# A change to a kernel

A Trainium2 kernel in raw Bass. Each change is traced through the code before it is run; then its result is given, and at the end why.

## The inputs

From the reference program:

~~~python
D_MODEL = 1024
BATCH = 1
SEQ = 256
DEPTH = 1
DEC_BATCH = 1
DEC_SEQ = 64
PAST_LEN = 128
CHUNK = 64
QBLOCK = 128
GLA_HEADS = 4
GLA_DK = D_MODEL // 8
GLA_DV = D_MODEL // 4
GLA_LOW_RANK = 16
GLA_TAU = 16.0
SB_HEADS = 16
SB_DH = D_MODEL // SB_HEADS
N_GROUPS = 4
EXPERTS_PER_GROUP = 8
N_EXPERTS = N_GROUPS * EXPERTS_PER_GROUP
TOP_K_IN_GROUP = 2
EXPERT_FF = D_MODEL // 2
DEEPNORM_ALPHA = (2.0 * DEPTH) ** 0.25
DEEPNORM_BETA = (8.0 * DEPTH) ** -0.25
LN_EPS = 1e-5
GLA_QK = GLA_HEADS * GLA_DK
GLA_V = GLA_HEADS * GLA_DV
SB_W = SB_HEADS * SB_DH
IN_SPLITS = (GLA_QK, GLA_QK, GLA_V, GLA_V, GLA_LOW_RANK, SB_W, SB_W, SB_W, D_MODEL, D_MODEL)
IN_WIDTH = sum(IN_SPLITS)
IN_OFFSETS = tuple(int(o) for o in np.cumsum(IN_SPLITS)[:-1])
kernel_name = "streaming_gla_stickbreak_hmoe"
~~~

The reference program's inputs, by name, type and shape:

~~~text
x_prompt: float32 [1, 256, 1024]
x_sample: float32 [1, 64, 1024]
cache_sb_k: float32 [1, 1, 128, 16, 64]
cache_sb_v: float32 [1, 1, 128, 16, 64]
state_gla: float32 [1, 1, 4, 128, 256]
c_prompt: float32 [1, 1024]
c_sample: float32 [1, 1024]
w_cond: float32 [1, 1024, 6144]
b_cond: float32 [1, 6144]
w_in: float32 [1, 1024, 8208]
w_gla_a2: float32 [1, 16, 512]
b_gla_a: float32 [1, 512]
gla_norm_g: float32 [1, 4, 256]
w_branch_a: float32 [1, 1024, 1024]
w_branch_b: float32 [1, 1024, 1024]
w_out: float32 [1, 1024, 1024]
ln1_g: float32 [1, 1024]
ln1_b: float32 [1, 1024]
w_group: float32 [1, 1024, 4]
b_group: float32 [1, 4]
w_router: float32 [1, 1024, 32]
b_router: float32 [1, 32]
w_exp_gate: float32 [1, 32, 1024, 512]
w_exp_up: float32 [1, 32, 1024, 512]
w_exp_down: float32 [1, 32, 512, 1024]
ln2_g: float32 [1, 1024]
ln2_b: float32 [1, 1024]
~~~

## The kernel

This version passes the check below. Parts that the changes do not touch are left out, as marked.

~~~python
from contextlib import ExitStack
import concourse.bass as bass
from concourse import mybir
F32 = mybir.dt.float32
BF16 = mybir.dt.bfloat16
I32 = mybir.dt.int32
ALU = mybir.AluOpType
ACT = mybir.ActivationFunctionType
AXX = mybir.AxisListType.X
P = 128
D = 1024
KT = D // P
SEQ, DSEQ, PAST = 256, 64, 128
T = SEQ + DSEQ
TR = (128, 128, 64)
TC = (slice(0, 128), slice(128, 256), slice(256, 320))
GH, DK, DV = 4, 128, 256
SH, SD = 16, 64
RANK = 16
NG, EPG = 4, 8
E = NG * EPG
# ... lines 22 to 24 left out
ALPHA = 2.0 ** 0.25
# ... lines 26 to 29 left out
SLOTS = 64
EXTRA = (2 * T) // SLOTS
ROUNDS = -(-T // SLOTS) - 1
CB = 512
CW = KT * CB
# ... lines 35 to 40 stand in the diff
        chunks.append((matrix, col))
        return len(chunks) - 1
# ... lines 43 to 75 left out
GROUPS, DENSE = projection_groups()
ND = len(DENSE)
# ... lines 78 to 82 left out
def build(nc, a, out):
    ctx = ExitStack()
    with ctx:
        def sb(name, shape, dt=F32, stack=ctx):
            return stack.enter_context(nc.sbuf_tensor(name, shape, dt))
        def sem(name):
            return ctx.enter_context(nc.semaphore(name))
        ident = sb("ident", [P, P])
        ones = sb("ones", [P, P])
        neg_tri = sb("neg_tri", [P, P])
        neg_ones = sb("neg_ones", [P, P])
        tri_strict = sb("tri_strict", [P, P])
# ... lines 95 to 104 left out
        q_iota = sb("q_iota", [P, 2])
        x_iota = sb("x_iota", [P, EXTRA])
        cols = sb("cols", [P, 72])
        silu_c = sb("silu_c", [P, KT, 32])
        mod = sb("mod", [P, 6 * KT, 2])
        total = sb("total", [P, GH])
        eps_col = sb("eps_col", [P, 1])
        stats = sb("stats", [P, 12, 12])
        mv = sb("mv", [P, 12, 2])
        rstd = sb("rstd", [P, 12])
        wts = sb("wts", [P, 2, 3])
        ring = [sb(f"ring{i}", [P, CW]) for i in range(DENSE_RING)]
# ... lines 117 to 126 left out
        s0 = sb("s0", [P, GH, DV], F32, s1)
# ... lines 128 to 133 left out
        cv = sb("cv", [P, D], F32, s1)
# ... lines 135 to 144 left out
        rows = ab[0][:, 0:P]
        xt = vb
        xn = on
        ck = wgt
# ... lines 149 to 156 left out
        merged = sb("merged", [P, KT, T], F32, s2)
        kbtok = sb("kbtok", [P, 3, D], F32, s2)
# ... lines 159 to 184 stand in the diff
        plan_f = sb("plan_f", [1, 2 * EXTRA + 1])
        plan_i = sb("plan_i", [1, 2 * EXTRA + 1], I32)
        first_slot = sb("first_slot", [P, EXTRA])
        onehot = sb("onehot", [P, 3, SLOTS])
# ... lines 189 to 208 stand in the diff
            pe_passed pool_passed""".split()
        S = {n: sem(n) for n in names}
        chunk_in = [sem(f"chunk_in{i}") for i in range(RING)]
        class Chain:
            def __init__(self, eng, s):
                self.eng, self.s, self.n = eng, s, 0
            def add(self, ins):
                self.n += 1
                return ins.then_inc(self.s, 1)
            def done(self):
                self.eng.wait_ge(self.s, self.n)
        def consumed(i):
            return S["proj_ready"], max(n for n, g in enumerate(GROUPS) if g[3] == i) + 1
# ... lines 222 to 227 stand in the diff
        SRC = {"cond": a["w_cond"][0], "in": a["w_in"][0], "ba": a["w_branch_a"][0], "bb": a["w_branch_b"][0],
# ... lines 229 to 231 left out
        def _(sp):
            def expert_chunk(e, q, slot):
                s = chunk_in[slot]
                dst = ring[slot]
                if q < 2:
                    w = (a["w_exp_gate"], a["w_exp_up"])[q][0]
                    src = w[bass.ds(e, 1)].rearrange("e (k p) n -> p (e k) n", p=P)
                    sp.dma_start(dst[:, :].rearrange("p (k n) -> p k n", k=KT), src).then_inc(s, 16)
# ... lines 240 to 269 stand in the diff
                with sp.Fori(0, n_over) as i:
                    e = sp.value_load(plan_i[0:1, bass.ds(i, 1)], min_val=0, max_val=E - 1)
                    for q in range(3):
                        sp.wait_ge(S[USED[q]], i + E)
# ... lines 274 to 278 left out
        def _(pool):
# ... lines 280 to 329 left out
            for j in range(ROUNDS):
                ch.done()
                lo, hi = E * j, E * j + E
# ... lines 333 to 351 left out
            pool.dma_start(x1[:, 0:2, :], a["x_prompt"][0].rearrange("(t p) d -> p t d", p=P)).then_inc(S["x1_in"], 16)
# ... lines 353 to 360 stand in the diff
            pool.dma_start(ln1[:, 0, :], a["ln1_g"][0].partition_broadcast(P)).then_inc(S["vecs_in"], 16)
            pool.dma_start(ln1[:, 1, :], a["ln1_b"][0].partition_broadcast(P)).then_inc(S["vecs_in"], 16)
# ... lines 363 to 369 left out
            scatter(0, 0, 0)
# ... lines 371 to 376 stand in the diff
            with pool.If(n_over > 0):
# ... lines 378 to 382 left out
            with pool.Else():
# ... lines 384 to 414 stand in the diff
            def take(name, i):
# ... lines 416 to 419 left out
                if name == "cr":
                    ins = X.activation(crow[:, :], src[:, 0:P], ACT.Copy)
                elif name == "ct":
                    ins = X.activation(mod[:, 4 * i:4 * i + 4, :], src[:, 0:P].rearrange("p (m c) -> p m c", c=32)[:, :, 0:2],
                                       ACT.Copy)
                elif name == "lra":
                    ins = X.activation(lraT[0:RANK, :], src[0:RANK, 0:T], ACT.Copy)
                elif name == "qa":
                    ins = X.activation(qa[:, i, :], src[:, 0:T], ACT.Copy, scale=DK ** -0.5)
                elif name == "qb":
                    ins = X.activation(qb[:, i, :], src[:, 0:T], ACT.Copy, scale=SD ** -0.5)
                elif name == "ka":
                    ins = X.activation(ka[:, i, :], src[:, 0:T], ACT.Copy)
                elif name == "kb":
                    ins = X.activation(kb[:, i, 0:T], src[:, 0:T], ACT.Copy)
                elif name in ("va", "vb"):
                    dst = va if name == "va" else vb
                    c, t = divmod(i, 3)
                    ins = X.activation(dst[0:TR[t], t, c * CB:c * CB + CB], src[0:TR[t], :], ACT.Copy)
                else:
                    dst = {"ga": ga, "gta": gta, "gtb": gtb}[name]
                    ins = X.activation(dst[:, i, :], src[:, 0:T], ACT.Copy)
                ins.then_inc(S["taken_act"], 1)
# ... lines 443 to 446 left out
                    take("ct", c)
# ... lines 448 to 459 stand in the diff
                act.wait_ge(S["xn_t"], k + 1)
                for g_, c in ((0, slice(0, SEQ)), (1, slice(SEQ, T))):
                    last = X.activation(hT[:, k, c], bank[3 + k % 2][:, c], ACT.Identity, bias=mod[:, k, g_:g_ + 1],
                                        scale=mod[:, KT + k, g_:g_ + 1])
# ... lines 464 to 505 left out
            for p in range(2):
                act.wait_ge(S["st_ready"], p + 3)
# ... lines 508 to 514 stand in the diff
                if h >= 2:
# ... lines 516 to 520 left out
                X.activation(b[:, :], b[:, :], ACT.Ln, bias=1.0).then_inc(S["l_ready"], 1)
            def weights(h):
                act.wait_ge(S["rest_ready"], h + 1)
                X.activation(wgt[h % 2][:, :], bank[5 + h % 3][:, :], ACT.Exp).then_inc(S["w_ready"], 1)
            gates = [(n, i) for n in ("ga", "gta", "gtb") for i in range(8)]
            done = 0
# ... lines 527 to 538 left out
            for src in (gta, gtb):
                ch.add(X.activation(src[:, :, :], src[:, :, :], ACT.Sigmoid))
            X.activation(ga[:, :, :], ga[:, :, :], ACT.Silu).then_inc(S["sig_ready"], 1)
# ... lines 542 to 550 stand in the diff
            X.activation(r1[:, 5, :], r1[:, 4, :], ACT.Exp).then_inc(S["ex_out"], 1)
            def rows_of(n):
                act.wait_ge(S["gather_ps"], n + 1)
                X.activation(xrow[:, :], bank[0][:, :], ACT.Copy).then_inc(S["xrow_ready"], 1)
            def silu(n):
                act.wait_ge(S["gu_ps"], n + 1)
                X.activation(gs[SLOTS:P, :], bank[1][0:SLOTS, :], ACT.Silu).then_inc(S["gs_ready"], 1)
            def rows_out(n, b, before):
                act.wait_ge(S["down_ps"], n + 1)
# ... lines 560 to 562 left out
            def step(n, b, before):
                silu(n)
                rows_of(n + 1)
                rows_out(n, b, before)
# ... lines 567 to 575 left out
            act.wait_ge(S["plan_ready"], 1)
            n_over = act.value_load(plan_i[0:1, 2 * EXTRA:2 * EXTRA + 1], min_val=0, max_val=EXTRA)
            with act.If(n_over > 0):
# ... lines 579 to 581 left out
                    rows_out(i + E, 0, i + E // 2)
# ... lines 583 to 590 stand in the diff
                act.dma_start(dst, x1[0:TR[t], t, :]).then_inc(S["stored"], 16)
            act.wait_ge(S["stored"], 16 * 5)
        @block.tensor
        def _(pe):
            mm = nc.tensor.matmul
            cur = [0]
            def chunk():
                i = cur[0]
                pe.wait_ge(chunk_in[i % DENSE_RING], dense_use(i))
# ... lines 600 to 611 left out
            def close(ins):
                g[0] += 1
                ins.then_inc(S["proj_ready"], 1)
# ... lines 615 to 801 left out
            done = 0
# ... lines 803 to 825 left out
            for j in range(KT):
# ... lines 827 to 831 left out
                for t in range(3):
                    n = TR[t]
                    last = nc.tensor.transpose(b[:, TC[t]], on[0:n, t, j * P:j * P + P], ident[0:n, 0:n])
                last.then_inc(S["on_t"], 1)
# ... lines 836 to 841 stand in the diff
            for i in range(8):
                feat(i, merged)
            for n in range(6):
# ... lines 845 to 847 left out
                if n >= 3:
                    pe.wait_ge(S["gm_added"], n - 2)
# ... lines 850 to 879 stand in the diff
                    pe.wait_ge(S["hb_ready"], n - 2)
# ... lines 881 to 902 stand in the diff
                    m = TR[t]
# ... lines 904 to 919 left out
            def gate_up(n, s, turn):
                pe.wait_ge(S["xg_ready"], n + 1)
                pe.wait_ge(chunk_in[s], turn(s))
                pe.wait_ge(chunk_in[s + 1], turn(s + 1))
                for k in range(KT):
                    for q in range(2):
                        last = mm(bank[1][64 * q:64 * q + 64, :], xg[:, k % 4, k // 4, :],
                                  ring[s + q][:, k * FF:k * FF + FF], start=(k == 0), stop=(k == KT - 1),
                                  skip_group_check=True)
                last.then_inc(S["gu_ps"], 1)
# ... lines 930 to 937 left out
            def down(n, s, turn):
                pe.wait_ge(S["he_ready"], n + 1)
                pe.wait_ge(chunk_in[s + 2], turn(s + 2))
                if not isinstance(n, int) or n:
                    pe.wait_ge(S["ys_ready"], n)
                for f in range(FT):
                    for c in range(2):
                        last = mm(bank[3][64 * c:64 * c + 64, :], he[:, f, :],
                                  ring[s + 2][:, f * D + c * CB:f * D + c * CB + CB], start=(f == 0),
                                  stop=(f == FT - 1), skip_group_check=True)
                last.then_inc(S["down_ps"], 1)
            def step(e, s, use):
                gate_up(e, s, use)
                gather(e + 1)
# ... lines 952 to 970 stand in the diff
                    use = lambda s: i * 16 + expert_use(s, len(range(0, E, 3)))
# ... lines 972 to 980 left out
        def _(dve):
            V = nc.vector
            ch = Chain(dve, S["dve_chain"])
            def tile_stats(i0, src, n):
                for c in range(2):
# ... lines 986 to 991 stand in the diff
                last = tile_stats(t, xt[0:TR[t], t, :], TR[t])
# ... lines 993 to 999 stand in the diff
                                ALU.mult).then_inc(S["xn_ready"], 1)
            def take_mod(first, n):
# ... lines 1002 to 1007 left out
                V.tensor_scalar(mod[:, s:s + 8, :], mod[:, s:s + 8, :], 1.0, None, ALU.add).then_inc(S["mod_ready"], 1)
# ... lines 1009 to 1095 left out
            for n in range(6):
# ... lines 1097 to 1100 left out
                for h in range(2):
                    ins = V.bn_stats(stats[0:m, 4 * t + 2 * p + h, 0:6], bank[5 + n % 3][0:m, h * DV:h * DV + DV])
# ... lines 1103 to 1111 left out
            V.tensor_tensor(mv[:, :, 1], mv[:, :, 1], mv[:, :, 0], ALU.add).then_inc(S["nrm_sum"], 1)
# ... lines 1113 to 1122 left out
            dve.wait_ge(S["ck_ready"], 2)
            for i in range(SH + 2):
# ... lines 1125 to 1131 stand in the diff
                        v = on[0:m, t, h * DV:h * DV + DV]
                        last = V.tensor_scalar(v, v, rstd[0:m, n:n + 1], None, ALU.mult)
# ... lines 1134 to 1136 left out
            for n in range(6):
                t, c = divmod(n, 2)
                dve.wait_ge(S["kb_t"], n + 1)
                V.tensor_copy(kbtok[0:TR[t], t, c * 512:c * 512 + 512], bank[5 + n % 3][0:TR[t], :]).then_inc(S["kb_tok"], 1)
            dve.wait_ge(S["taken_act"], taken_count(group_index("ct", 11), "act"))
            take_mod(16, 32)
            dve.wait_ge(S["sig_ready"], 1)
            for j in range(KT):
# ... lines 1145 to 1153 stand in the diff
                n = g0 + 8 + j
                dve.wait_ge(S["proj_ready"], n + 1)
                V.tensor_tensor(gtb[:, j, :], bank[n % PROJ_BANKS][:, 0:T], gtb[:, j, :], ALU.mult).then_inc(S["taken_dve"], 1)
            dve.wait_ge(S["mod_ready"], 2)
            for j in range(KT):
# ... lines 1159 to 1162 left out
                    dve.wait_ge(S["merged_ready"], KT)
                V.tensor_scalar(gmT[:, j, 0:SEQ], src[:, 0:SEQ], mod[:, 16 + j, 0:1], None, ALU.mult)
# ... lines 1165 to 1231 stand in the diff
                ch.done()
            gl, el = lg[:, :, 0:NG], lg[:, :, NG:NG + E]
# ... lines 1234 to 1242 left out
            V.tensor_tensor(r4[0][:, :, :], gl, wide(r1[:, 0, :], NG), ALU.subtract).then_inc(S["ex_in"], 1)
# ... lines 1244 to 1253 left out
            V.tensor_tensor(r1[:, 4, :], r1[:, 2, :], r1[:, 1, :], ALU.subtract).then_inc(S["ex_in"], 1)
# ... lines 1255 to 1259 left out
            last.then_inc(S["rank_in"], 1)
            dve.wait_ge(S["ex_out"], 2)
            op(V.tensor_reduce(r1[:, 6, :], r4[1][:, :, :], AXX, ALU.add))
            op(V.tensor_scalar(r1[:, 7, :], r1[:, 5, :], 1.0, None, ALU.add))
            op(V.tensor_tensor(r1[:, 8, :], r1[:, 6, :], r1[:, 7, :], ALU.mult))
            op(V.reciprocal(wts[:, 0, :], r1[:, 8, :]))
# ... lines 1266 to 1284 stand in the diff
                V.tensor_copy(vcol[:, :], val[:, :, bass.ds(e, 1)].rearrange("p t e -> p (t e)"))\
# ... lines 1286 to 1289 left out
                else:
                    V.tensor_scalar(pcol[:, :], src, shift, None, ALU.subtract).then_inc(S["pcol_ready"], 1)
# ... lines 1292 to 1301 left out
            def gated(n):
                dve.wait_ge(S["gs_ready"], n + 1)
                V.tensor_tensor(gs[0:SLOTS, :], gs[SLOTS:P, :], bank[1][SLOTS:P, :], ALU.mult).then_inc(S["hrow_ready"], 1)
# ... lines 1305 to 1307 left out
            def step(n, r):
                one_hots(n + 1, n + 1, None)
# ... lines 1310 to 1317 stand in the diff
            with dve.Fori(0, (E - 3) // 6) as it:
                for r in range(2, 8):
                    dve.wait_ge(S[f"scattered{r % 2}"], it * 48 + 16 * (r // 2))
# ... lines 1321 to 1338 left out
            for t in range(3):
# ... lines 1340 to 1342 left out
                op(V.tensor_scalar(y1, y1, wts[0:m, 0, t:t + 1], None, ALU.mult))
# ... lines 1344 to 1354 stand in the diff
_OUTS = [("y_prompt", (1, SEQ, D)), ("y_sample", (1, DSEQ, D)), ("sb_k_prompt", (1, 1, SEQ, SH, SD)),
         ("sb_v_prompt", (1, 1, SEQ, SH, SD)), ("gla_state_prompt", (1, 1, GH, DK, DV)),
# ... lines 1357 to 1373 left out
~~~

## The check

Each version is built for the chip and then run in the instruction-level simulator with its race detector on. The run must end, and the outputs must be finite and agree with the reference within bounds. A version can fail by a data race, a semaphore race, a deadlock, NaN or inf, wrong values, a read of memory that it has not written, or a refusal by the build. The simulator fills memory that was never written with NaN and refuses most reads of bytes that still belong to an earlier tile.

## Change 1, to the kernel above

~~~diff
--- before.py
+++ after.py
@@ -35,6 +35,7 @@
 DENSE_RING = 3
 RING = 9
 LEVELS = 8
+NORM_ORDER = (0, 1, 3, 2, 4, 5)
 def projection_groups():
     groups, chunks = [], []
     def chunk(matrix, col):
@@ -159,26 +160,26 @@
         s2.close()
         s3 = ExitStack()
         h2T = sb("h2T", [P, KT, T], F32, s3)
-        ln1 = sb("ln1", [P, 2, D], F32, s3)
         gmT = sb("gmT", [P, KT, T], F32, s3)
-        x2n = sb("x2n", [P, 3, D], F32, s3)
         s3.close()
         ring += [sb(f"ring{i}", [P, CW]) for i in range(DENSE_RING, RING)]
         x1 = sb("x1", [P, 3, D])
         hf = sb("hf", [P, 3, D])
+        x2n = hf
         gf_rows = sb("gf_rows", [P, 2, D])
-        diag = sb("diag", [P, P])
+        ones_b = sb("ones_b", [P, P], BF16)
+        tri_b = sb("tri_b", [P, P], BF16)
         w_route = sb("w_route", [P, KT, NG + E])
-        b_route = sb("b_route", [1, NG + E])
+        b_route = sb("b_route", [NG + E, 1])
         lg = sb("lg", [P, 3, NG + E])
         r4 = [sb(f"r4_{i}", [P, 3, NG]) for i in range(4)]
         r32 = [sb(f"r32_{i}", [P, 3, E]) for i in range(3)]
         r1 = sb("r1", [P, 16, 3])
         oh2 = sb("oh2", [P, 3, E])
-        chosen = sb("chosen", [P, 3, E])
+        chosen = sb("chosen", [P, 3, E], BF16)
         pos = sb("pos", [P, 3, E])
         val = sb("val", [P, 3, E])
-        rep = sb("rep", [P, 3, ROUNDS, E])
+        rep = sb("rep", [P, 3, ROUNDS, E], BF16)
         q_rep = sb("q_rep", [P, P])
         flags = sb("flags", [P, 4])
         pick = sb("pick", [P, EXTRA])
@@ -189,20 +190,25 @@
         pcol = sb("pcol", [P, 3])
         vcol = sb("vcol", [P, 3])
         sidx = [sb(f"sidx{i}", [P, 1], I32) for i in range(3)]
+        s4 = ExitStack()
+        ln1 = sb("ln1", [P, 2, D], F32, s4)
+        s4.close()
         xrow = sb("xrow", [P, CB])
         xg = sb("xg", [P, 4, 2, SLOTS])
         gs = sb("gs", [P, FF])
+        ystage = [sb(f"ystage{i}", [P, CB]) for i in range(2)]
         he = sb("he", [P, FT, SLOTS])
-        ystage = [sb(f"ystage{i}", [P, CB]) for i in range(2)]
-        comb = [ring[6 + t // 2][:, (t % 2) * 2 * D:(t % 2 + 1) * 2 * D] for t in range(3)]
-        ln2 = ring[8][:, 0:2 * D].rearrange("p (a d) -> p a d", a=2)
+        diag = ystage[1]
+        lgT = xrow[0:NG + E, 0:T]
+        comb = [ring[3 + t // 2][:, (t % 2) * 2 * D:(t % 2 + 1) * 2 * D] for t in range(3)]
+        ln2 = ring[5][:, 0:2 * D].rearrange("p (a d) -> p a d", a=2)
         ybuf = nc.dram_tensor("expert_rows", [4 * T, CB], F32, kind="Internal").ap()
         bank = [ctx.enter_context(nc.psum_tensor(f"bank{i}", [P, 512], F32)) for i in range(8)]
         names = """const_ready rows_in x_in lra_in misc_in vecs_in x1_in cols_t silu_ready mod_ready xn_ready xn_t h_dve h_act proj_ready taken_act taken_dve xla_ps la_ready b_ps b_ready
             dec_ready exp_ready pd_ready lev_ps lev_taken lev_added kd_ready ke_ready ke_t ket_ready
             st_ps st_ready qe_ready go_ps go_ready ck_t ck_ready z_ready l_ready sp_ready rest_ready w_ready
             o_ready o_taken kb_t kb_tok on_ready on_t oa_ready sig_ready merged_ready gm_t gm_added
-            norm_ready norm_t h2_ready lg_ps lg_ready ex_in ex_out rank_in rank_ps pos_ready hb_t hb_ready
+            norm_ready norm_t h2_dve h2_act lgt_ps lgt_ready lg_ps lg_ready ex_in ex_out rank_in rank_ps pos_ready hb_t hb_ready
             flag_ready xr_ps pick_ready plan_ps plan_ready gfr_in gfr_ps gf_ready onehot_ready gather_ps xrow_ready
             xg_t xg_ready gu_ps gs_ready hrow_ready he_t he_ready down_ps ys_ready scattered0 scattered1 comb_in0 comb_in1 comb_in2
             vcol_ready pcol_ready fin_ready stored act_chain dve_chain pool_chain gla_stored rstd_ready nrm_sum
@@ -222,6 +228,8 @@
         USED = ("gu_ps", "gu_ps", "down_ps")
         def dense_use(i):
             return 16 * (i // DENSE_RING + 1)
+        def base(e):
+            return 3 * (-e % 3)
         def expert_use(s, turn):
             before = len(range(s, ND, DENSE_RING)) if s < DENSE_RING else 0
             return 16 * (before + turn + 1)
@@ -240,30 +248,39 @@
                 else:
                     src = a["w_exp_down"][0][bass.ds(e, 1)].rearrange("e (k p) n -> p (e k) n", p=P)
                     sp.dma_start(dst[:, :].rearrange("p (k n) -> p k n", k=FT), src).then_inc(s, 16)
+            sp.dma_start(rows[0:8, :], a["c_prompt"].rearrange("a (k p) -> (a k) p", p=P)).then_inc(S["rows_in"], 16)
+            sp.dma_start(rows[8:16, :], a["c_sample"].rearrange("a (k p) -> (a k) p", p=P)).then_inc(S["rows_in"], 16)
+            sp.dma_start(rows[16:64, :], a["b_cond"].rearrange("a (k p) -> (a k) p", p=P)).then_inc(S["rows_in"], 16)
+            sp.dma_start(rows[64:72, :], a["gla_norm_g"].rearrange("a h (j p) -> (a h j) p", p=P)).then_inc(S["rows_in"], 16)
             for i, (name, c0) in enumerate(DENSE):
                 if i >= DENSE_RING:
                     sp.wait_ge(*consumed(i - DENSE_RING))
                 src = SRC[name].rearrange("(k p) n -> p k n", p=P)[:, :, c0:c0 + CB]
                 sp.dma_start(ring[i % DENSE_RING][:, :].rearrange("p (k n) -> p k n", k=KT), src)\
                   .then_inc(chunk_in[i % DENSE_RING], 16)
-            for m in range(RING):
-                if m < DENSE_RING:
-                    last = max(range(m, ND, DENSE_RING))
-                    sp.wait_ge(*consumed(last))
-                elif m == DENSE_RING:
-                    sp.wait_ge(S["hb_ready"], 6)
-                    sp.wait_ge(S["lg_ready"], 3)
-                    sp.wait_ge(S["stored"], 32)
-                expert_chunk(m // 3, m % 3, m)
+            sp.wait_ge(*consumed(DENSE.index(("bb", CB))))
+            expert_chunk(1, 1, 7)
+            expert_chunk(1, 2, 8)
+            for q in range(3):
+                sp.wait_ge(*consumed(max(range(q, ND, DENSE_RING))))
+                expert_chunk(0, q, q)
+            sp.wait_ge(S["stored"], 32)
+            sp.wait_ge(*consumed(ND - 1))
+            expert_chunk(1, 0, 6)
+            sp.wait_ge(S["gm_t"], 6)
+            expert_chunk(2, 1, 4)
+            expert_chunk(2, 2, 5)
+            sp.wait_ge(S["hb_t"], 6)
+            expert_chunk(2, 0, 3)
             with sp.Fori(0, E // 3 - 1) as it:
                 for r in range(3):
                     for q in range(3):
                         sp.wait_ge(S[USED[q]], it * 3 + (r + 1))
-                        expert_chunk(it * 3 + (3 + r), q, 3 * r + q)
+                        expert_chunk(it * 3 + (3 + r), q, base(r) + q)
             for e in (30, 31):
                 for q in range(3):
                     sp.wait_ge(S[USED[q]], e - 2)
-                    expert_chunk(e, q, (3 * e + q) % RING)
+                    expert_chunk(e, q, base(e) + q)
             sp.wait_ge(S["plan_ready"], 1)
             n_over = sp.value_load(plan_i[0:1, 2 * EXTRA:2 * EXTRA + 1], min_val=0, max_val=EXTRA)
             with sp.If(n_over > 0):
@@ -353,8 +370,8 @@
             pool.dma_start(x1[0:64, 2, :], a["x_sample"][0]).then_inc(S["x1_in"], 16)
             pool.dma_start(w_route[:, :, 0:NG], a["w_group"][0].rearrange("(k p) n -> p k n", p=P)).then_inc(S["x1_in"], 16)
             pool.dma_start(w_route[:, :, NG:NG + E], a["w_router"][0].rearrange("(k p) n -> p k n", p=P)).then_inc(S["x1_in"], 16)
-            pool.dma_start(b_route[:, 0:NG], a["b_group"]).then_inc(S["x1_in"], 16)
-            pool.dma_start(b_route[:, NG:NG + E], a["b_router"]).then_inc(S["x1_in"], 16)
+            pool.dma_start(b_route[0:NG, :], a["b_group"].rearrange("a n -> n a")).then_inc(S["x1_in"], 16)
+            pool.dma_start(b_route[NG:NG + E, :], a["b_router"].rearrange("a n -> n a")).then_inc(S["x1_in"], 16)
             for j in range(KT):
                 pool.wait_ge(S["taken_dve"], KT + j + 1)
                 pool.tensor_tensor(merged[:, j, :], merged[:, j, :], gtb[:, j, :], ALU.add).then_inc(S["merged_ready"], 1)
@@ -371,6 +388,9 @@
             with pool.Fori(0, (E - 2) // 6) as it:
                 for r in range(1, 7):
                     scatter(it * 6 + r, r % 3, r % 2)
+            pool.wait_ge(S["down_ps"], E - 2)
+            pool.dma_start(ln2[:, 0, :], a["ln2_g"][0].partition_broadcast(P)).then_inc(S["vecs_in"], 16)
+            pool.dma_start(ln2[:, 1, :], a["ln2_b"][0].partition_broadcast(P)).then_inc(S["vecs_in"], 16)
             scatter(E - 1, (E - 1) % 3, (E - 1) % 2)
             pool.wait_ge(S["plan_ready"], 1)
             n_over = pool.value_load(plan_i[0:1, 2 * EXTRA:2 * EXTRA + 1], min_val=0, max_val=EXTRA)
@@ -384,31 +404,20 @@
                 pool.wait_ge(S["scattered1"], 8 * E)
                 pool.wait_ge(S["scattered0"], 8 * E)
                 pool.nop()
-            pool.wait_ge(S["down_ps"], E)
             for t in range(3):
                 n = TR[t]
                 pool.dma_start(comb[t][0:n, :], ybuf[4 * P * t:4 * P * t + 4 * n, :].rearrange("(p k) d -> p (k d)", k=4))\
                     .then_inc(S[f"comb_in{t}"], 16)
-            pool.dma_start(ln2[:, 0, :], a["ln2_g"][0].partition_broadcast(P)).then_inc(S["vecs_in"], 16)
-            pool.dma_start(ln2[:, 1, :], a["ln2_b"][0].partition_broadcast(P)).then_inc(S["vecs_in"], 16)
         @block.scalar
         def _(act):
             ch = Chain(act, S["act_chain"])
             X = nc.scalar
-            act.dma_start(rows[0:8, :], a["c_prompt"].rearrange("a (k p) -> (a k) p", p=P)).then_inc(S["rows_in"], 16)
-            act.dma_start(rows[8:16, :], a["c_sample"].rearrange("a (k p) -> (a k) p", p=P)).then_inc(S["rows_in"], 16)
-            act.dma_start(rows[16:64, :], a["b_cond"].rearrange("a (k p) -> (a k) p", p=P)).then_inc(S["rows_in"], 16)
-            act.dma_start(rows[64:72, :], a["gla_norm_g"].rearrange("a h (j p) -> (a h j) p", p=P)).then_inc(S["rows_in"], 16)
             act.dma_start(xt[:, 0:2, :], a["x_prompt"][0].rearrange("(t p) d -> p t d", p=P)).then_inc(S["x_in"], 16)
             act.dma_start(xt[0:64, 2, :], a["x_sample"][0]).then_inc(S["x_in"], 16)
             act.wait_ge(S["const_ready"], 1)
             act.dma_start(w_lra[:, :, :], a["w_in"][0].rearrange("(k p) n -> p k n", p=P)[:, :, 3072:3088]).then_inc(S["lra_in"], 16)
             act.dma_start(wa2[0:RANK, :], a["w_gla_a2"][0]).then_inc(S["lra_in"], 16)
             act.dma_start(wa2[RANK:RANK + 1, :], a["b_gla_a"]).then_inc(S["lra_in"], 16)
-            act.dma_start(s0[:, :, :], a["state_gla"][0, 0].rearrange("h k v -> k h v")).then_inc(S["misc_in"], 16)
-            act.dma_start(cv[:, :], a["cache_sb_v"][0, 0].rearrange("s h d -> s (h d)")).then_inc(S["misc_in"], 16)
-            act.dma_start(ck[0][:, :], a["cache_sb_k"][0, 0].rearrange("s h d -> s (h d)")[:, 0:512]).then_inc(S["misc_in"], 16)
-            act.dma_start(ck[1][:, :], a["cache_sb_k"][0, 0].rearrange("s h d -> s (h d)")[:, 512:D]).then_inc(S["misc_in"], 16)
             act.wait_ge(S["cols_t"], 1)
             X.activation(silu_c[:, :, 0:2], bank[7][:, 0:16].rearrange("p (g k) -> p k g", g=2), ACT.Silu).then_inc(S["silu_ready"], 1)
             g = [0]
@@ -448,12 +457,15 @@
             def conds():
                 while GROUPS[g[0]][0] in ("cr", "ct"):
                     take(*GROUPS[g[0]][:2])
-            def rsqrt(i0, n):
-                ch.add(X.activation(rstd[:, i0:i0 + n], mv[:, i0:i0 + n, 1], ACT.Ln, bias=eps_col[:, 0:1]))
-                ch.done()
-                X.activation(rstd[:, i0:i0 + n], rstd[:, i0:i0 + n], ACT.Exp, scale=-0.5).then_inc(S["rstd_ready"], 1)
+            def deviation(i0, n):
+                X.activation(rstd[:, i0:i0 + n], mv[:, i0:i0 + n, 1], ACT.Sqrt, bias=eps_col[:, 0:1])\
+                    .then_inc(S["rstd_ready"], 1)
             act.wait_ge(S["nrm_sum"], 1)
-            rsqrt(0, 3)
+            deviation(0, 3)
+            act.dma_start(s0[:, :, :], a["state_gla"][0, 0].rearrange("h k v -> k h v")).then_inc(S["misc_in"], 16)
+            act.dma_start(cv[:, :], a["cache_sb_v"][0, 0].rearrange("s h d -> s (h d)")).then_inc(S["misc_in"], 16)
+            act.dma_start(ck[0][:, :], a["cache_sb_k"][0, 0].rearrange("s h d -> s (h d)")[:, 0:512]).then_inc(S["misc_in"], 16)
+            act.dma_start(ck[1][:, :], a["cache_sb_k"][0, 0].rearrange("s h d -> s (h d)")[:, 512:D]).then_inc(S["misc_in"], 16)
             take_cond(0, 4)
             act.wait_ge(S["mod_ready"], 1)
             for k in range(1, KT, 2):
@@ -508,7 +520,7 @@
                 act.dma_start(out["gla_state_sample"][0, 0].rearrange("h k v -> k h v")[:, 2 * p:2 * p + 2, :],
                               ab[p][:, :].rearrange("p (h v) -> p h v", h=2)).then_inc(S["gla_stored"], 16)
             act.wait_ge(S["nrm_sum"], 2)
-            rsqrt(0, 12)
+            deviation(0, 12)
             def soft(h):
                 b = ab[h % 2]
                 act.wait_ge(S["z_ready"], h + 1)
@@ -542,9 +554,20 @@
             act.wait_ge(S["kb_tok"], 6)
             act.dma_start(out["sb_k_prompt"][0, 0].rearrange("(t p) h d -> p t (h d)", p=P), kbtok[:, 0:2, :]).then_inc(S["stored"], 16)
             act.dma_start(out["sb_k_sample"][0, 0].rearrange("s h d -> s (h d)"), kbtok[0:64, 2, :]).then_inc(S["stored"], 16)
-            for n in range(2):
+            for n, i in enumerate(NORM_ORDER):
                 act.wait_ge(S["nrm_sum"], 3 + n)
-                rsqrt(0, 3)
+                deviation(i, 1)
+            for k in range(1, KT, 2):
+                act.wait_ge(S["norm_t"], k + 1)
+                for g_, c in ((0, slice(0, SEQ)), (1, slice(SEQ, T))):
+                    last = X.activation(h2T[:, k, c], bank[3 + k % 2][:, c], ACT.Identity, bias=mod[:, 24 + k, g_:g_ + 1],
+                                        scale=mod[:, 32 + k, g_:g_ + 1])
+                last.then_inc(S["h2_act"], 1)
+            for n in range(6):
+                t, c = divmod(n, 2)
+                act.wait_ge(S["hb_t"], n + 1)
+                X.activation(hf[0:TR[t], t, c * 512:c * 512 + 512], bank[5 + n % 3][0:TR[t], :], ACT.Copy)\
+                    .then_inc(S["hb_ready"], 1)
             act.wait_ge(S["ex_in"], 1)
             X.activation(r4[1][:, :, :], r4[0][:, :, :], ACT.Exp).then_inc(S["ex_out"], 1)
             act.wait_ge(S["ex_in"], 2)
@@ -583,8 +606,9 @@
                 act.nop()
             with act.Else():
                 act.nop()
-            act.wait_ge(S["nrm_sum"], 5)
-            rsqrt(0, 3)
+            for t in range(3):
+                act.wait_ge(S["nrm_sum"], 9 + t)
+                deviation(t, 1)
             for t in range(3):
                 act.wait_ge(S["fin_ready"], t + 1)
                 dst = out["y_prompt"][0][t * P:t * P + P, :] if t < 2 else out["y_sample"][0]
@@ -836,6 +860,12 @@
             pe.wait_ge(S["oa_ready"], KT)
             for i in range(8):
                 feat(i, oaT)
+                if i % 2 == 0:
+                    pe.wait_ge(S["gfr_in"], i // 2 + 1)
+                    if i:
+                        pe.wait_ge(S["gf_ready"], i // 2)
+                    mm(bank[5][:, :], ones[:, :], diag[:, :], start=True, stop=True).then_inc(S["gfr_ps"], 1)
+            pe.wait_ge(S["gf_ready"], 4)
             for i in range(8):
                 feat(i, obT)
             pe.wait_ge(S["merged_ready"], KT)
@@ -850,30 +880,7 @@
                 for j in range(4):
                     last = nc.tensor.transpose(b[0:TR[t], j * P:j * P + P], gmT[:, 4 * c + j, TC[t]], ident[:, :])
                 last.then_inc(S["gm_t"], 1)
-            for n in range(2 * KT):
-                g_, j = divmod(n, KT)
-                pe.wait_ge(S["gfr_in"], n + 1)
-                if n >= 8:
-                    pe.wait_ge(S["gf_ready"], 2)
-                mm(bank[1 + j // 4][:, (j % 4) * P:(j % 4 + 1) * P], ones[:, :], diag[:, :], start=True, stop=True)\
-                    .then_inc(S["gfr_ps"], 1)
-            pe.wait_ge(S["norm_ready"], 1)
-            for k in range(KT):
-                b = bank[3 + k % 2]
-                if k >= 2:
-                    pe.wait_ge(S["h2_ready"], k - 1)
-                for t in range(3):
-                    n = TR[t]
-                    last = nc.tensor.transpose(b[:, TC[t]], x2n[0:n, t, k * P:k * P + P], ident[0:n, 0:n])
-                last.then_inc(S["norm_t"], 1)
-            pe.wait_ge(S["h2_ready"], KT)
-            pe.wait_ge(S["x1_in"], 96)
-            for t in range(3):
-                lo = bank[0][0:TR[t], 40 * t:40 * t + NG + E]
-                for k in range(KT):
-                    mm(lo, h2T[:, k, TC[t]], w_route[:, k, :], start=(k == 0), stop=False)
-                mm(lo, ones[0:1, 0:TR[t]], b_route[:, :], start=False, stop=True).then_inc(S["lg_ps"], 1)
-            for n in range(6):
+            def turn_modulated(n):
                 t, c = divmod(n, 2)
                 b = bank[5 + n % 3]
                 if n >= 3:
@@ -881,22 +888,42 @@
                 for j in range(4):
                     last = nc.tensor.transpose(b[0:TR[t], j * P:j * P + P], h2T[:, 4 * c + j, TC[t]], ident[:, :])
                 last.then_inc(S["hb_t"], 1)
+            def logits(k):
+                pe.wait_ge(S["h2_act" if k % 2 else "h2_dve"], k // 2 + 1)
+                return mm(bank[0][0:NG + E, 0:T], w_route[:, k, :], h2T[:, k, :], start=(k == 0), stop=(k == KT - 1))
+            pe.wait_ge(S["x1_in"], 96)
+            pe.wait_ge(S["gm_added"], 6)
+            pe.wait_ge(S["norm_ready"], 3)
+            for k in range(KT):
+                b = bank[3 + k % 2]
+                if k >= 2:
+                    logits(k - 2)
+                for t in range(3):
+                    n = TR[t]
+                    last = nc.tensor.transpose(b[:, TC[t]], x2n[0:n, t, k * P:k * P + P], ident[0:n, 0:n])
+                last.then_inc(S["norm_t"], 1)
+            for k in (KT - 2, KT - 1):
+                last = logits(k)
+            last.then_inc(S["lgt_ps"], 1)
+            turn_modulated(0)
+            pe.wait_ge(S["lgt_ready"], 1)
+            for t in range(3):
+                nc.tensor.transpose(bank[1][0:TR[t], 40 * t:40 * t + NG + E], lgT[:, TC[t]], ident[0:NG + E, 0:NG + E])\
+                    .then_inc(S["lg_ps"], 1)
+            for n in range(1, 6):
+                turn_modulated(n)
             pe.wait_ge(S["rank_in"], 1)
             for t in range(3):
                 r = bank[1][:, E * t:E * t + E]
                 for u in range(t):
-                    mm(r, ones[:, :], chosen[:, u, :], start=(u == 0), stop=False)
-                mm(r, tri_strict[:, :], chosen[:, t, :], start=(t == 0), stop=True)
+                    mm(r, ones_b[:, :], chosen[:, u, :], start=(u == 0), stop=False)
+                mm(r, tri_b[:, :], chosen[:, t, :], start=(t == 0), stop=True)
             for t in range(3):
                 last = mm(bank[1][:, 128:129], rep[:, t, :, :].rearrange("p j e -> p (j e)"),
-                          ones[:, 0:1], start=(t == 0), stop=(t == 2))
+                          ones_b[:, 0:1], start=(t == 0), stop=(t == 2))
             last.then_inc(S["rank_ps"], 1)
             pe.wait_ge(S["flag_ready"], 1)
-            mm(bank[2][:, 0:1], tri_strict[:, :], flags[:, 0:1], start=True, stop=True).then_inc(S["xr_ps"], 1)
-            pe.wait_ge(S["pick_ready"], 1)
-            mm(bank[2][:, 64:64 + EXTRA], q_rep[:, :], pick[:, :], start=True, stop=True)
-            mm(bank[2][0:1, 96:96 + EXTRA], q_iota[:, 0:1], pick[:, :], start=True, stop=True)
-            mm(bank[2][0:1, 128:129], flags[:, 0:1], ones[:, 0:1], start=True, stop=True).then_inc(S["plan_ps"], 1)
+            mm(bank[4][:, 0:1], tri_strict[:, :], flags[:, 0:1], start=True, stop=True).then_inc(S["xr_ps"], 1)
             def gather(n):
                 pe.wait_ge(S["onehot_ready"], n + 1)
                 for t in range(3):
@@ -952,19 +979,22 @@
                 turn_hidden(e)
                 turn_rows(e + 1)
                 down(e, s, use)
-            pe.wait_ge(S["plan_ready"], 1)
             pe.wait_ge(S["hb_ready"], 6)
-            pe.wait_ge(S["gf_ready"], 4)
             gather(0)
+            pe.wait_ge(S["pick_ready"], 1)
+            mm(bank[4][:, 64:64 + EXTRA], q_rep[:, :], pick[:, :], start=True, stop=True)
+            mm(bank[4][0:1, 96:96 + EXTRA], q_iota[:, 0:1], pick[:, :], start=True, stop=True)
+            mm(bank[4][0:1, 128:129], flags[:, 0:1], ones[:, 0:1], start=True, stop=True).then_inc(S["plan_ps"], 1)
             turn_rows(0)
             step(0, 0, lambda s: expert_use(s, 0))
             with pe.Fori(0, (E - 2) // 3) as it:
                 for r in range(1, 4):
-                    step(it * 3 + r, 3 * (r % 3), lambda s, r=r: it * 16 + expert_use(s, r // 3))
+                    step(it * 3 + r, base(r), lambda s, r=r: it * 16 + expert_use(s, r // 3))
             last_use = lambda s: expert_use(s, (E - 1) // 3)
-            gate_up(E - 1, 3 * ((E - 1) % 3), last_use)
+            pe.wait_ge(S["plan_ready"], 1)
+            gate_up(E - 1, base(E - 1), last_use)
             turn_hidden(E - 1)
-            down(E - 1, 3 * ((E - 1) % 3), last_use)
+            down(E - 1, base(E - 1), last_use)
             n_over = pe.value_load(plan_i[0:1, 2 * EXTRA:2 * EXTRA + 1], min_val=0, max_val=EXTRA)
             with pe.If(n_over > 0):
                 with pe.Fori(0, n_over) as i:
@@ -986,6 +1016,10 @@
                     ch.add(V.bn_stats(stats[0:n, i0, 6 * c:6 * c + 6], src[:, c * 512:c * 512 + 512]))
                 ch.done()
                 return V.bn_aggr(mv[0:n, i0, :], stats[0:n, i0, :])
+            def reciprocal(n, i0, count):
+                dve.wait_ge(S["rstd_ready"], n)
+                ch.add(V.reciprocal(rstd[:, i0:i0 + count], rstd[:, i0:i0 + count]))
+                ch.done()
             dve.wait_ge(S["const_ready"], 1)
             dve.wait_ge(S["x_in"], 32)
             for t in range(3):
@@ -993,7 +1027,7 @@
             last.then_inc(S["nrm_sum"], 1)
             dve.wait_ge(S["silu_ready"], 1)
             ch.add(V.tensor_copy(cols[:, :], bank[7][:, 0:72]))
-            dve.wait_ge(S["rstd_ready"], 1)
+            reciprocal(1, 0, 3)
             for t in range(3):
                 n = TR[t]
                 V.tensor_scalar(xn[0:n, t, :], xt[0:n, t, :], mv[0:n, t, 0:1], rstd[0:n, t:t + 1], ALU.subtract,
@@ -1125,7 +1159,7 @@
                 if i < SH:
                     soft_sum(i)
                 if i == 2:
-                    dve.wait_ge(S["rstd_ready"], 2)
+                    reciprocal(2, 0, 12)
                     for n in range(12):
                         t, h = divmod(n, GH)
                         m = TR[t]
@@ -1145,9 +1179,24 @@
                 dve.wait_ge(S["on_t"], j + 1)
                 V.scalar_tensor_tensor(out=oaT[:, j, :], in0=bank[3 + j % 2][:, 0:T], scalar=cols[:, 64 + j:65 + j],
                                        in1=ga[:, j, :], op0=ALU.mult, op1=ALU.mult).then_inc(S["oa_ready"], 1)
+            ch.add(V.tensor_copy(ones_b[:, :], ones[:, :]))
+            ch.add(V.tensor_copy(tri_b[:, :], tri_strict[:, :]))
+            ch.add(V.memset(lg[:, :, :], 0.0))
+            def diagonals(n):
+                g_, c = divmod(n, 2)
+                V.tensor_tensor(diag[:, :].rearrange("p (j i) -> p j i", j=4), ident[:, :].unsqueeze(1).to_broadcast([P, 4, P]),
+                                mod[:, 40 + 4 * c:44 + 4 * c, g_].unsqueeze(2).to_broadcast([P, 4, P]), ALU.mult)\
+                    .then_inc(S["gfr_in"], 1)
+            diagonals(0)
             g0 = group_index("ba", 0)
             for j in range(KT):
                 n = g0 + j
+                if j % 2:
+                    dve.wait_ge(S["gfr_ps"], j // 2 + 1)
+                    c = j // 2
+                    V.tensor_copy(gf_rows[:, c // 2, (c % 2) * 512:(c % 2) * 512 + 512], bank[5][:, :]).then_inc(S["gf_ready"], 1)
+                    if j < KT - 1:
+                        diagonals(c + 1)
                 dve.wait_ge(S["proj_ready"], n + 1)
                 V.tensor_tensor(merged[:, j, :], bank[n % PROJ_BANKS][:, 0:T], gta[:, j, :], ALU.mult).then_inc(S["taken_dve"], 1)
             for j in range(KT):
@@ -1165,67 +1214,54 @@
                 V.tensor_scalar(gmT[:, j, SEQ:T], src[:, SEQ:T], mod[:, 16 + j, 1:2], None, ALU.mult)\
                     .then_inc(S["taken_dve"], 1)
             dve.wait_ge(S["x1_in"], 96)
-            for n in range(6):
-                t, c = divmod(n, 2)
+            def residual(t):
                 m = TR[t]
-                v = x1[0:m, t, c * 512:c * 512 + 512]
-                dve.wait_ge(S["gm_t"], n + 1)
-                V.scalar_tensor_tensor(out=v, in0=v, scalar=ALPHA, in1=bank[5 + n % 3][0:m, :], op0=ALU.mult,
-                                       op1=ALU.add).then_inc(S["gm_added"], 1)
-            for n in range(2 * KT):
-                g_, j = divmod(n, KT)
-                if n:
-                    dve.wait_ge(S["gfr_ps"], n)
-                if n == 8:
-                    for c in range(2):
-                        V.tensor_copy(gf_rows[:, 0, c * 512:c * 512 + 512], bank[1 + c][:, :]).then_inc(S["gf_ready"], 1)
-                V.tensor_scalar(diag[:, :], ident[:, :], mod[:, 40 + j, g_:g_ + 1], None, ALU.mult).then_inc(S["gfr_in"], 1)
-            dve.wait_ge(S["gfr_ps"], 16)
-            for c in range(2):
-                V.tensor_copy(gf_rows[:, 1, c * 512:c * 512 + 512], bank[1 + c][:, :]).then_inc(S["gf_ready"], 1)
-            dve.wait_ge(S["gm_added"], 6)
-            def norm_stats():
-                for t in range(3):
-                    last = tile_stats(t, x1[0:TR[t], t, :], TR[t])
-                last.then_inc(S["nrm_sum"], 1)
-            def affine_norm(vec):
-                for t in range(3):
-                    m = TR[t]
-                    ch.add(V.scalar_tensor_tensor(out=x1[0:m, t, :], in0=x1[0:m, t, :], scalar=mv[0:m, t, 0:1],
-                                                  in1=vec[0:m, 0, :], op0=ALU.subtract, op1=ALU.mult))
-                ch.done()
-                for t in range(3):
-                    m = TR[t]
-                    yield V.scalar_tensor_tensor(out=x1[0:m, t, :], in0=x1[0:m, t, :], scalar=rstd[0:m, t:t + 1],
-                                                 in1=vec[0:m, 1, :], op0=ALU.mult, op1=ALU.add)
-            norm_stats()
+                for c in range(2):
+                    n = 2 * t + c
+                    v = x1[0:m, t, c * 512:c * 512 + 512]
+                    dve.wait_ge(S["gm_t"], n + 1)
+                    V.scalar_tensor_tensor(out=v, in0=v, scalar=ALPHA, in1=bank[5 + n % 3][0:m, :], op0=ALU.mult,
+                                           op1=ALU.add).then_inc(S["gm_added"], 1)
+                dve.wait_ge(S["gm_added"], 2 * t + 2)
+                tile_stats(t, x1[0:m, t, :], m).then_inc(S["nrm_sum"], 1)
+            def affine(t, n, vec):
+                m = TR[t]
+                v = x1[0:m, t, :]
+                ch.add(V.scalar_tensor_tensor(out=v, in0=v, scalar=mv[0:m, t, 0:1], in1=vec[0:m, 0, :],
+                                              op0=ALU.subtract, op1=ALU.mult))
+                reciprocal(n, t, 1)
+                return V.scalar_tensor_tensor(out=v, in0=v, scalar=rstd[0:m, t:t + 1], in1=vec[0:m, 1, :],
+                                              op0=ALU.mult, op1=ALU.add)
+            def mixed(t, n):
+                ch.add(affine(t, n, ln1))
+                ch.done()
+                tile_stats(3 + t, x1[0:TR[t], t, :], TR[t]).then_inc(S["nrm_sum"], 1)
+            def normed(t, n):
+                m = TR[t]
+                reciprocal(n, 3 + t, 1)
+                V.tensor_scalar(x2n[0:m, t, :], x1[0:m, t, :], mv[0:m, 3 + t, 0:1], rstd[0:m, 3 + t:4 + t],
+                                ALU.subtract, ALU.mult).then_inc(S["norm_ready"], 1)
+            residual(0)
+            residual(1)
             dve.wait_ge(S["vecs_in"], 32)
-            dve.wait_ge(S["rstd_ready"], 3)
-            for ins in affine_norm(ln1):
-                ch.add(ins)
-            ch.done()
-            norm_stats()
-            dve.wait_ge(S["rstd_ready"], 4)
-            for t in range(3):
-                m = TR[t]
-                last = V.tensor_scalar(x2n[0:m, t, :], x1[0:m, t, :], mv[0:m, t, 0:1], rstd[0:m, t:t + 1],
-                                       ALU.subtract, ALU.mult)
-            last.then_inc(S["norm_ready"], 1)
-            for k in range(KT):
+            mixed(0, 3)
+            residual(2)
+            mixed(1, 4)
+            normed(0, 5)
+            mixed(2, 6)
+            normed(1, 7)
+            normed(2, 8)
+            for k in range(0, KT, 2):
                 dve.wait_ge(S["norm_t"], k + 1)
                 b = bank[3 + k % 2]
                 V.tensor_scalar(h2T[:, k, 0:SEQ], b[:, 0:SEQ], mod[:, 32 + k, 0:1], mod[:, 24 + k, 0:1], ALU.mult, ALU.add)
                 V.tensor_scalar(h2T[:, k, SEQ:T], b[:, SEQ:T], mod[:, 32 + k, 1:2], mod[:, 24 + k, 1:2], ALU.mult,
-                                ALU.add).then_inc(S["h2_ready"], 1)
-            ch.add(V.memset(lg[:, :, :], 0.0))
-            ch.done()
-            dve.wait_ge(S["lg_ps"], 3)
-            for t in range(3):
-                V.tensor_copy(lg[0:TR[t], t, :], bank[0][0:TR[t], 40 * t:40 * t + NG + E]).then_inc(S["lg_ready"], 1)
-            for n in range(6):
-                t, c = divmod(n, 2)
-                dve.wait_ge(S["hb_t"], n + 1)
-                V.tensor_copy(hf[0:TR[t], t, c * 512:c * 512 + 512], bank[5 + n % 3][0:TR[t], :]).then_inc(S["hb_ready"], 1)
+                                ALU.add).then_inc(S["h2_dve"], 1)
+            dve.wait_ge(S["lgt_ps"], 1)
+            V.tensor_scalar(lgT, bank[0][0:NG + E, 0:T], b_route[:, 0:1], None, ALU.add).then_inc(S["lgt_ready"], 1)
+            for t in range(3):
+                dve.wait_ge(S["lg_ps"], t + 1)
+                V.tensor_copy(lg[0:TR[t], t, :], bank[1][0:TR[t], 40 * t:40 * t + NG + E]).then_inc(S["lg_ready"], 1)
             dve.wait_ge(S["lg_ready"], 3)
             def op(ins):
                 ch.add(ins)
@@ -1266,19 +1302,10 @@
             op(V.tensor_tensor(wts[:, 1, :], wts[:, 0, :], r1[:, 5, :], ALU.mult))
             op(V.tensor_tensor(val[:, :, :], oh2[:, :, :], wide(tokval[:, :], E), ALU.add))
             dve.wait_ge(S["rank_ps"], 1)
+            V.tensor_tensor(flags[:, 0:1], bank[1][:, 128:129], q_iota[:, 1:2], ALU.is_gt).then_inc(S["flag_ready"], 1)
             op(V.scalar_tensor_tensor(out=pos[:, :, :], in0=chosen[:, :, :], scalar=-FAR,
                                       in1=bank[1][:, 0:3 * E].rearrange("p (t e) -> p t e", t=3), op0=ALU.mult, op1=ALU.add))
             op(V.tensor_scalar(pos[:, :, :], pos[:, :, :], FAR, None, ALU.add))
-            V.tensor_tensor(flags[:, 0:1], bank[1][:, 128:129], q_iota[:, 1:2], ALU.is_gt).then_inc(S["flag_ready"], 1)
-            dve.wait_ge(S["xr_ps"], 1)
-            op(V.tensor_copy(flags[:, 1:2], bank[2][:, 0:1]))
-            V.tensor_scalar(pick[:, :], x_iota[:, :], flags[:, 1:2], flags[:, 0:1], ALU.is_equal, ALU.mult)\
-                .then_inc(S["pick_ready"], 1)
-            dve.wait_ge(S["plan_ps"], 1)
-            op(V.tensor_copy(first_slot[:, :], bank[2][:, 64:64 + EXTRA]))
-            op(V.tensor_copy(plan_i[0:1, 0:EXTRA], bank[2][0:1, 96:96 + EXTRA]))
-            op(V.memset(plan_i[0:1, EXTRA:2 * EXTRA], 0))
-            V.tensor_copy(plan_i[0:1, 2 * EXTRA:2 * EXTRA + 1], bank[2][0:1, 128:129]).then_inc(S["plan_ready"], 1)
             def one_hots(n, e, shift):
                 if not isinstance(n, int) or n:
                     dve.wait_ge(S["gather_ps"], n)
@@ -1310,8 +1337,16 @@
                 gated(n)
                 turned(n)
                 gathered(n + 1, r)
-            dve.wait_ge(S["plan_ready"], 1)
             one_hots(0, 0, None)
+            dve.wait_ge(S["xr_ps"], 1)
+            op(V.tensor_copy(flags[:, 1:2], bank[4][:, 0:1]))
+            V.tensor_scalar(pick[:, :], x_iota[:, :], flags[:, 1:2], flags[:, 0:1], ALU.is_equal, ALU.mult)\
+                .then_inc(S["pick_ready"], 1)
+            dve.wait_ge(S["plan_ps"], 1)
+            op(V.tensor_copy(first_slot[:, :], bank[4][:, 64:64 + EXTRA]))
+            op(V.tensor_copy(plan_i[0:1, 0:EXTRA], bank[4][0:1, 96:96 + EXTRA]))
+            op(V.memset(plan_i[0:1, EXTRA:2 * EXTRA], 0))
+            V.tensor_copy(plan_i[0:1, 2 * EXTRA:2 * EXTRA + 1], bank[4][0:1, 128:129]).then_inc(S["plan_ready"], 1)
             gathered(0, 0)
             step(0, 1)
             step(1, 2)
@@ -1344,11 +1379,11 @@
                 op(V.scalar_tensor_tensor(out=y1, in0=y2, scalar=wts[0:m, 1, t:t + 1], in1=y1, op0=ALU.mult, op1=ALU.add))
                 op(V.tensor_tensor(y1, y1, gf_rows[0:m, t // 2, :], ALU.mult))
                 op(V.scalar_tensor_tensor(out=x1[0:m, t, :], in0=x1[0:m, t, :], scalar=ALPHA, in1=y1, op0=ALU.mult, op1=ALU.add))
-            norm_stats()
+            for t in range(3):
+                tile_stats(t, x1[0:TR[t], t, :], TR[t]).then_inc(S["nrm_sum"], 1)
             dve.wait_ge(S["vecs_in"], 64)
-            dve.wait_ge(S["rstd_ready"], 5)
-            for ins in affine_norm(ln2):
-                ins.then_inc(S["fin_ready"], 1)
+            for t in range(3):
+                affine(t, 9 + t, ln2).then_inc(S["fin_ready"], 1)
 _INS = ['x_prompt', 'x_sample', 'cache_sb_k', 'cache_sb_v', 'state_gla', 'c_prompt', 'c_sample', 'w_cond', 'b_cond',
         'w_in', 'w_gla_a2', 'b_gla_a', 'gla_norm_g', 'w_branch_a', 'w_branch_b', 'w_out', 'ln1_g', 'ln1_b', 'w_group',
         'b_group', 'w_router', 'b_router', 'w_exp_gate', 'w_exp_up', 'w_exp_down', 'ln2_g', 'ln2_b']
~~~

### Trace

1. The hunks, in order.
 - NORM_ORDER gives an order for six one-column deviations.
 - Buffers: `x2n = hf`; `ln1` moves to s4; `diag = ystage[1]`; `lgT` lies in `xrow`; `chosen`, `rep`, `ones_b` and `tri_b` are BF16; `b_route` becomes [36,1]; `comb` moves to ring 3-4 and `ln2` to ring 5.
 - Semaphores: h2_dve, h2_act, lgt_ps and lgt_ready are new.
 - SP: rows DMAs, expert slots through `base`, early loads into ring 3-8.
 - Pool: b_route columns, ln2 earlier, `down_ps >= E` removed.
 - ACT: Sqrt deviations, odd k of h2T, the hf copies.
 - PE: gf_rows product on bank 5, logits transposed into bank 0 then bank 1, plan on bank 4.
 - DVE: reciprocal, diagonals, residual/mixed/normed, lg copies, plan after `one_hots(0)`.

2. Aliases. ln1 is 2·1024·4 = 8192 B. After `s4.close()`, xrow takes 2048 B, xg 4·2·64·4 = 2048, gs 2048 and ystage0 2048, together 8192. ystage1, which is diag, starts just past ln1, so a live diag and ln1 do not meet. lgT overwrites ln1 after `normed(2, 8)`, when the same engine has read ln1 through `ch.done()`. Space falls: diag loses 512 B, rep 768 and chosen 192, against 512 for the two BF16 constants. Which older s1/s2 tensors lie under these addresses is left out.

3. Slots. base(0)=0, base(1)=6, base(2)=3. Experts 1, 4, ..., 31 use slots 6-8, with 11 loads; `last_use` asks 16·(10+1)=176, which is 11 loads. Expert 2 uses 3-5 and expert 29 is the last there. A middle trip, it=4, r=2: expert 14 waits 4·16+16=80 on slot 3, which is load five (2, 5, 8, 11, 14). Expert 30 goes to slot 0 and 31 to slot 6 on both queues. These agree.

4. Ring 3 covers bytes 0-16K of the region and ring 4 16-32K; h2T is 0-10K and gmT 10-20K. Ring 4 and 5 loads wait `gm_t` 6, after PE has read gmT; ring 3 waits `hb_t` 6, after the last h2T transpose, with logits earlier on PE. Ring 6 waits stored 32 and the last dense use. The tenants under rings 7 and 8 are left out.

5. May ln2 and comb overwrite live weights? `down_ps >= 30` means experts 0-29 are finished, 29 being the last in slots 3-5. Overflow experts use slots 0-2. That closes the removed `down_ps >= E`. vecs_in reaches 32 before its first waiter passes and 64 only after the late DMAs.

6. Norm counts. DVE raises nrm_sum as 3: column 0, 4: column 1, 5: column 3 (mixed 0), 6: column 2, 7: column 4, 8: column 5. ACT takes 0, 1, 3, 2, 4, 5. Then `mixed(0,3)`, `mixed(1,4)`, `normed(0,5)`, `mixed(2,6)`, `normed(1,7)`, `normed(2,8)` each wait for exactly their own deviation. The last three are nrm_sum 9-11 with rstd 9-11. No cycle: residual(2) needs gm_t 6, whose PE wait gm_added 3 is met by residual(1).

7. diag. PE waits gfr_in i/2+1; diagonals(0) stands before DVE's loop. At j=1 DVE waits gfr_ps 1, copies bank 5, raises gf_ready 1 and rewrites diag for c=1. PE at i=2 needs gfr_in 2 and gf_ready 1, both given before DVE waits on proj_ready there. At i=6 the fourth product lands, and j=7 copies it. The mod columns 40-47 come from `take_mod(16, 32)`, whose body is mostly left out; diag now reads them before `mod_ready` 2. Whether its bias adds are closed by a chain wait cannot be seen, though the printed in-place +1 needs one itself.

8. h2T. Bank 3 (even k) is read by DVE, bank 4 (odd k) by ACT. Before reuse, PE calls `logits(k - 2)`, which waits h2_dve or h2_act at k//2+1: k=2 waits h2_dve 1, k=3 waits h2_act 1, k=7 waits h2_act 3. Each reader uses the whole bank only after its three transposes. Bank 0 accumulates k=0..7 in one group while the transposes go elsewhere. hf is overwritten only after hb_t, and PE has then read x2n.

9. The logits' way back. PE runs, with no wait between trips:
 `nc.tensor.transpose(bank[1][0:TR[t], 40 * t:40 * t + NG + E], ...).then_inc(S["lg_ps"], 1)`.
 DVE runs `dve.wait_ge(S["lg_ps"], t + 1)` and then `V.tensor_copy(lg[0:TR[t], t, :], bank[1][0:TR[t], 40 * t:...])`. The removed line was `dve.wait_ge(S["lg_ps"], 3)`.
 Question: can DVE read bank 1 while PE writes it? At t=0 the wait passes on lg_ps = 1; DVE reads columns 0-35, partitions 0-127. PE's t=1 write is columns 40-75, partitions 0-127, and t=2 is columns 80-115, partitions 0-63. Nothing holds either back until DVE's read. The columns are disjoint, but all are in the same 2 KiB bank and the same quadrants. The Trainium skill on PSUM says that TensorE writing and VectorE reading one bank and quadrant at once is a collision even at disjoint columns, and asks for guarding by bank and quadrant. The next PE wait there, `hb_ready`, concerns banks 5-7. This stays open: an unordered pair on bank 1.

10. Rest of bank 1: rank products wait rank_in, after lg was read; the single rank_ps increment closes them. DVE reads pos from bank 1 after raising flag_ready, and the product released by it goes to bank 4. gate_up(0) needs xg_ready, later on DVE.

11. Plan. xr product, flag copy, pick_ready, then three products into bank 4 before plan_ps; DVE's `bank[4][:, 0:1]` copy precedes pick. gather(0) needs only onehot 0 and hb_ready 6, so no cycle. The bank of turn_rows is left out.

12. BF16 holds only 0 and 1 in tri_b, ones_b, and one-hot-like chosen and rep; products accumulate in fp32 PSUM, so counts stay exact. Both operands of each such matmul are BF16. b_route is written at partitions 0-3 and 4-35 before x1_in 96, on which both PE and DVE wait.

13. Weighing: slots, norm counts, aliases and the plan's new place hold. The one fault in printed lines is step 9: DVE's first lg copy and PE's second and third transposes share bank 1 with no order. It would be met as a PSUM bank conflict where the detector judges by bank; only a byte-wise judgement would let it through. The forecast is a race on bank 1.

Verdict before the run: it fails with a data race (chance of passing: 38 in 100).

### Result

The version failed with a data race.

~~~text
PsumBankConflict: PSUM bank conflict (core 0): DVE READ(bank1) and the earlier PE WRITE(bank1) both use PSUM bank 1, partitions 0-31, and nothing orders them: the earlier instruction is PE instruction #1571 and engine DVE is only synchronized with PE instructions through #1569.
Prior Instruction I-2983 :  PE Matmult out=[dt.float32@bank1_set+80:[[512, 64], [1, 36]]] in=[dt.float32@ident_set:[[128, 36], [1, 36]], dt.float32@xrow_set+256:[[512, 36], [1, 64]]] start_tensor_calc=True stop_tensor_calc=True is_transpose=True tile_size=(64, 64) tile_position=(0, 0)  update:S[lg_ps]++1
Current Instruction I-3890 : DVE TensorCopy wait:S[lg_ps]>=1 out=[dt.float32@lg_set:[[108, 128], [1, 36]]] in=[dt.float32@bank1_set:[[512, 128], [1, 36]]]  update:S[lg_ready]++1
~~~

## Trying a fix

Step 9 found this. The message's PE write at `bank1_set+80` with 64 rows is the t=2 transpose, PE #1571. DVE's t=0 copy, waiting `S[lg_ps]>=1`, is ordered only through #1569. The repair puts all three transposes before DVE's first read.

~~~diff
--- before.py
+++ after.py
@@ -1260,6 +1260,6 @@
             dve.wait_ge(S["lgt_ps"], 1)
             V.tensor_scalar(lgT, bank[0][0:NG + E, 0:T], b_route[:, 0:1], None, ALU.add).then_inc(S["lgt_ready"], 1)
-            for t in range(3):
-                dve.wait_ge(S["lg_ps"], t + 1)
+            dve.wait_ge(S["lg_ps"], 3)
+            for t in range(3):
                 V.tensor_copy(lg[0:TR[t], t, :], bank[1][0:TR[t], 40 * t:40 * t + NG + E]).then_inc(S["lg_ready"], 1)
             dve.wait_ge(S["lg_ready"], 3)
~~~

PE raises `lg_ps` three times with no DVE copy needed in between, so waiting for 3 cannot deadlock and covers every write to bank 1. PE returns to that bank only after `rank_in`, later on DVE. No count or buffer changes. The other printed bank handovers look closed; the risk is a second fault that this one hid, in reused SBUF whose earlier tenants are left out, or around `mod` in `diagonals`. Chance of passing: 77 in 100.

The patched version passed the check.

The pass confirms that waiting for `lg_ps` 3 before the first copy is enough and that no second fault was hidden from this check; the patched version was not run on a chip. The patch cures the fault by ordering all three transposes before the reads. It gives up letting DVE's first copies overlap PE's later transposes, which could not be kept while both touch the same quadrants of one bank. The rest of the change stays.

## Why change 1 failed

The deciding rule goes by bank and partitions, not by columns: by the Trainium skill's PSUM page, a TensorE write and a VectorE read of one bank and quadrant at the same time collide even at disjoint columns. The old kernel was protected by one wait for `lg_ps` 3 before its copies from bank 0.

A chip would be exposed too: on overlap it raises `PSUM_COLLISION` and the reader may get wrong data.

The trace in hindsight. The forecast was right, by step 9, which found the removed `lg_ps` wait of 3 and the shared bank 1. Step 7 left open the `mod` columns 40-47 behind `take_mod`, whose body is mostly left out. Steps 2 and 4 could not see the older tenants of reused addresses, and step 11 left the bank of `turn_rows` unseen. The patched version keeps all these lines, so the check found no fault in them; step 13's doubt whether the detector judges by bank is settled by the message.

To carry over. When several matmuls or transposes into one PSUM bank each raise a semaphore and the reader's wait for all of them is split into one wait per piece, check what orders the reader against the later writes to the same bank and quadrants, disjoint columns included.
